# A change to a kernel

A Trainium2 kernel in raw Bass. Each change is traced through the code before it is run; then its result is given, and at the end why.

## The inputs

From the reference program:

~~~python
D_MODEL = 1024
BATCH = 1
SEQ = 512
DEPTH = 1
MIX_WIDTH = D_MODEL
HEAD_DIM = 64
N_HEADS = (MIX_WIDTH // 2) // HEAD_DIM
N_KV_HEADS = 2
ATTN_WIDTH = N_HEADS * HEAD_DIM
KV_WIDTH = N_KV_HEADS * HEAD_DIM
CONV_CH = MIX_WIDTH - ATTN_WIDTH
CONV_GROUPS = CONV_CH // HEAD_DIM
CONV_W = 31
IN_WIDTH = ATTN_WIDTH + 2 * KV_WIDTH + 2 * CONV_CH
Q_BLOCK = 128
GRID_W = 64
ROPE_THETA = 10000.0
ROPE_AXIS_DIM = HEAD_DIM // 2
N_KEYS = 128
N_EXPERTS = N_KEYS * N_KEYS
PEER_HEADS = 8
PEER_DQ = 256
PEER_TOPK = 16
TOKEN_CHUNK = 128
EPS = 1e-6
NORM_EPS = 1e-6
RWKV_HEAD = 64
RWKV_HEADS = D_MODEL // RWKV_HEAD
RWKV_DIM = RWKV_HEADS * RWKV_HEAD
DECAY_LORA = 64
ICLR_LORA = 64
GATE_LORA = 160
GN_EPS = 64e-5
RWKV_SPLIT = (RWKV_DIM, RWKV_DIM, RWKV_DIM, DECAY_LORA, ICLR_LORA, GATE_LORA)
RWKV_COLS = sum(RWKV_SPLIT)
NSA_HEAD = 64
NSA_HEADS = D_MODEL // NSA_HEAD
NSA_GROUPS = 4
NSA_HPG = NSA_HEADS // NSA_GROUPS
NSA_KV = NSA_GROUPS * NSA_HEAD
CMP_BLOCK = 32
SLC_BLOCK = 64
def setup_inputs(seed=0):
    out = dict(first_inputs(seed))
    for name, value in second_inputs(seed + 1).items():
        if name != "x":
            out[name + "_2"] = value
    return out
def setup_inputs(seed=0):
    import zlib
    import numpy as np
    out = dict(_drawn_inputs(seed))
    spreads = {}
    factors = {'q_norm_g': 7.224,
     'k_norm_g': 7.859,
     'conv_ln_b': 3.293,
     'rwkv_ln_b_2': 3.805,
     'cmp_pos_k_2': 8.0,
     'ffn_conv_b_2': 3.555}
    for name, (base, spread) in spreads.items():
        noise = np.random.default_rng([zlib.crc32(name.encode()), seed]).standard_normal(out[name].shape)
        drawn = base * np.exp(spread * noise) if base else spread * noise
        out[name] = __import__('jax').numpy.asarray(drawn.astype(out[name].dtype))
    for name, factor in factors.items():
        out[name] = (out[name] * factor).astype(out[name].dtype)
    return out
~~~

## The kernel

This version passes the check below. Parts that the changes do not touch are left out, as marked.

~~~python
import math
from contextlib import ExitStack
import numpy as np
import concourse.bass as bass
from concourse import mybir
F32 = mybir.dt.float32
BF16 = mybir.dt.bfloat16
U32 = mybir.dt.uint32
ALU = mybir.AluOpType
ACT = mybir.ActivationFunctionType
AX = mybir.AxisListType.X
P = 128
D = 1024
S = 512
NT = S // P
KD = D // P
# ... lines 17 to 19 left out
ATT = NH * HD
QKV = ATT + 2 * NKV * HD
CONV_CH = 512
KC = CONV_CH // P
TAPS = 31
PAD = (TAPS - 1) // 2
GRID_W = 64
# ... lines 27 to 32 stand in the diff
NSA_COLS = 2608
NSA_HEADS, NSA_G = 16, 4
GN_EPS = 64e-5
CMP_BLOCK, CMP_STRIDE = 32, 16
N_CMP = (S - CMP_BLOCK) // CMP_STRIDE + 1
D_FF = 2816
KF = D_FF // P
# ... lines 40 to 54 left out
def pairs(eng, lo, hi, body):
    n = (hi - lo) // 2
    if n > 1:
        with eng.Fori(0, n) as i:
            body(2 * i + lo, lo % 2, i + lo // 2)
            body(2 * i + (lo + 1), (lo + 1) % 2, i + (lo + 1) // 2)
        lo += 2 * n
    for c in range(lo, hi):
        body(c, c % 2, c // 2)
def at(step, least):
    return not isinstance(step, int) or step >= least
class Core:
    def __init__(self, nc, dram, ctx):
        self.nc, self.dram, self.ctx = nc, dram, ctx
        self.ps = ctx.enter_context(nc.psum_tensor("banks", [P, 8, 512], F32))
        self.sems = []
    def sb(self, name, shape, dt=F32):
        return self.ctx.enter_context(self.nc.sbuf_tensor(name, shape, dt))
    def sem(self, name):
        self.sems.append(self.nc.alloc_semaphore(name))
        return self.sems[-1]
# ... lines 76 to 82 left out
def load_constants(k):
    nc = k.nc
    k.cols = k.sb("cols", [P, N_COLUMNS])
    k.ident = k.sb("ident", [P, P])
    k.x = k.sb("x_tokens", [P, NT, D])
    k.xh = k.sb("act_hi", [P, KD, S], BF16)
    k.xl = k.sb("act_lo", [P, KD, S], BF16)
    loaded = k.sem("constants_loaded")
    with nc.Block() as block:
        @block.sync
        def _(sp):
            sp.dma_start(k.x[:], k.dram["x"].rearrange("(t p) d -> p t d", p=P)).then_inc(loaded, 16)
            sp.dma_start(k.cols[:], k.dram["cols"]).then_inc(loaded, 16)
            sp.dma_start(k.ident[:], k.dram["ident"]).then_inc(loaded, 16)
            sp.wait_ge(loaded, 48)
def normalize_to_columns(k, name, gain):
    nc, ps = k.nc, k.ps
    with ExitStack() as stage:
# ... lines 101 to 108 left out
        with nc.Block() as block:
            @block.scalar
            def _(act):
                for t in range(NT):
                    act.activation(xn[:, t, :], k.x[:, t, :], ACT.Square, accum_out=st[:, 0, t:t + 1]).then_inc(squares, 1)
                act.wait_ge(stats, 1)
                act.activation(st[:, 2, :], st[:, 1, :], ACT.Sqrt).then_inc(root, 1)
                for d in range(KD):
                    act.wait_ge(turned, d + 1)
                    act.activation(k.xh[:, d, :], ps[:, d, :], ACT.Copy, scale=k.col(gain, d)).then_inc(hi_done, 1)
# ... lines 119 to 132 left out
            def _(pe):
                for d in range(KD):
                    for t in range(NT):
                        if d == 0:
                            pe.wait_ge(scaled, t + 1)
                        last = pe.transpose(ps[:, d, t * P:(t + 1) * P], xn[:, t, d * P:(d + 1) * P], k.ident[:])
                    last.then_inc(turned, 1)
# ... lines 140 to 146 left out
def stream_product(k, name, runs, kt=KD, acts=None, helper=None, helper_frees=False, helper_waits=None, takes=4):
    nc, ps = k.nc, k.ps
# ... lines 149 to 154 left out
    with ExitStack() as stage:
# ... lines 156 to 167 left out
        taken = k.sem(f"{name}_bank_taken")
# ... lines 169 to 175 left out
        with nc.Block() as block:
            @block.sync
            def _(sp):
                def load(c, slot, turn, r, local):
                    if at(c, 2):
                        sp.wait_ge(lo_done, c + (QS - 2))
                    for a, src in r.source(local):
                        sp.dma_start(raw[:, slot, :, a:a + src.shape[-1]], src).then_inc(landed[slot], 16)
# ... lines 184 to 191 left out
            def _(act):
                def high(c, slot, turn, r, local):
                    if isinstance(c, int) and c == 0:
                        for q, rows in enumerate(quarters):
                            act.wait_ge(first_landed[q], 16 * pieces[0])
                            act.copy(wh[:, 0, rows, 0:r.width], raw[:, 0, rows, 0:r.width]).then_inc(hi_done, 1)
# ... lines 198 to 201 left out
                    act.copy(wh[:, slot, :, 0:r.width], raw[:, slot, :, 0:r.width]).then_inc(hi_done, 1)
                def help_chunk(c, slot, r, local):
                    for j in range(r.ops):
                        act.wait_ge(ready, 4 * c + (j + 1))
                        if helper_waits is not None:
                            helper_waits(act, taken, c, j)
# ... lines 208 to 216 left out
                def step(c, slot, turn, r, local):
                    high(c, slot, turn, r, local)
                    if isinstance(local, int) and local == 0:
                        before = runs[runs.index(r) - 1]
                        help_chunk(c - 1, 1 - slot, before, before.count - 1)
                    else:
                        help_chunk(c - 1, 1 - slot, r, local - 1)
# ... lines 224 to 228 left out
            def _(dve):
                def low(c, slot, r):
                    if isinstance(c, int) and c == 0:
                        for q, rows in enumerate(quarters):
                            dve.wait_ge(hi_done, q + 1)
                            dve.tensor_tensor(wl[:, 0, rows, 0:r.width], raw[:, 0, rows, 0:r.width],
                                              wh[:, 0, rows, 0:r.width], ALU.subtract).then_inc(lo_done, 1)
                        return
                    dve.wait_ge(hi_done, c + QS)
                    dve.tensor_tensor(wl[:, slot, :, 0:r.width], raw[:, slot, :, 0:r.width],
                                      wh[:, slot, :, 0:r.width], ALU.subtract).then_inc(lo_done, 1)
                def take_chunk(c, slot, r, local):
                    for j in range(r.ops):
# ... lines 242 to 246 left out
                        if last is not None:
                            last.then_inc(taken, 1)
                low(0, 0, runs[0])
                for r, s in zip(runs, starts):
                    def step(c, slot, turn, r=r, s=s):
                        low(c, slot, r)
                        take_chunk(c - 1, 1 - slot, r, c - 1 - s)
# ... lines 254 to 260 left out
            def _(pe):
                def rows_of_bank(slot, r, j, rows):
                    xh, xl = acts[j]
# ... lines 264 to 274 left out
                def product(c, slot, turn, r, local):
                    pe.wait_ge(lo_done, c + QS)
                    for j in range(r.ops):
                        if at(c, 2):
                            pe.wait_ge(helped if helper_frees else taken, 4 * c + (j - 7))
# ... lines 280 to 295 left out
def mix_heads_and_conv(k, qkv, ag):
    nc, ps = k.nc, k.ps
    NQK = NH + NKV
    with ExitStack() as stage:
        def sb(name, shape, dt=F32):
            return stage.enter_context(nc.sbuf_tensor(name, shape, dt))
# ... lines 302 to 331 left out
        expd = k.sem("att_exp")
# ... lines 333 to 347 left out
        with nc.Block() as block:
            @block.sync
            def _(sp):
                sp.dma_start(rope[:], k.dram["rope"].rearrange("(t p) c -> p t c", p=P)).then_inc(loaded, 16)
                sp.dma_start(gains[:], k.dram["qk_gains"]).then_inc(loaded, 16)
            @block.gpsimd
            def _(pool):
                pool.memset(hp[:, :, 0:PAD], 0.0)
                pool.memset(hp[:, :, PAD + S:], 0.0).then_inc(padded, 1)
            @block.vector
            def _(dve):
# ... lines 359 to 420 left out
                for c in range(4):
                    dve.wait_ge(att_hi, c + 1)
                    dve.tensor_tensor(k.xl[:, c, :], ps[:, c, :], k.xh[:, c, :], ALU.subtract).then_inc(att_lo, 1)
# ... lines 424 to 431 left out
                for t in range(NT):
                    dve.tensor_scalar(cv[:, t, :], ps[:, 4 + t, :], mv[:, t, 0:1], ln[:, 2, t:t + 1],
                                      ALU.subtract, ALU.mult).then_inc(conv_scaled, 1)
# ... lines 435 to 438 left out
            def _(act):
# ... lines 440 to 446 left out
                for c in range(2):
                    act.copy(kT[:, c, :], ps[:, 4 + c, :]).then_inc(qk_kept, 1)
                def exponent(u):
# ... lines 450 to 453 left out
                    act.activation(prob[:, u % 2, :], ps[:, u % 2, :], ACT.Exp, bias=negmax[:, t, h:h + 1],
                                   accum_out=rowsum[:, t, h:h + 1]).then_inc(expd, 1)
                def keep(u):
                    act.wait_ge(p_turned, u + 1)
                    if u >= 2:
                        act.wait_ge(summed, u - 1)
                    act.copy(probT[:, u % 2], ps[:, 2 + u % 2, :].rearrange("p (s t) -> p s t", t=P)).then_inc(p_kept, 1)
# ... lines 461 to 465 left out
                for c in range(4):
                    act.wait_ge(att_turned, c + 1)
                    act.copy(k.xh[:, c, :], ps[:, c, :]).then_inc(att_hi, 1)
                act.wait_ge(steps, DVE_LN_STEP)
                act.activation(ln[:, 1, :], ln[:, 0, :], ACT.Sqrt).then_inc(conv_root, 1)
                for c in range(KC):
# ... lines 472 to 475 left out
                    act.copy(k.xh[:, 4 + c, :], silu[:, c, :]).then_inc(conv_act, 1)
            @block.tensor
            def _(pe):
# ... lines 479 to 483 left out
                def score(u):
                    t, h = units[u]
                    pe.wait_ge(qk_kept, 6)
                    if u >= 2:
                        pe.wait_ge(expd, u - 1)
                    lo = HD * (h % 2)
                    pe.matmul(ps[:, u % 2, :], qT[lo:lo + HD, h // 2, t * P:(t + 1) * P],
                              kT[lo:lo + HD, h // 4, :], start=True, stop=True).then_inc(scored, 1)
                def turn(u):
                    pe.wait_ge(expd, u + 1)
# ... lines 494 to 498 left out
                def weigh(u):
# ... lines 500 to 508 left out
                score(0)
                for u in range(NU):
                    if u + 1 < NU:
                        score(u + 1)
                    turn(u)
                    if u >= 1:
                        weigh(u - 1)
                weigh(NU - 1)
                pe.wait_ge(normed, NT)
                for c in range(4):
                    for t in range(NT):
                        last = pe.transpose(ps[:, c, t * P:(t + 1) * P], att[:, t, c * P:(c + 1) * P], k.ident[:])
                    last.then_inc(att_turned, 1)
                pe.wait_ge(conv_done, KC * TAPS)
                for t in range(NT):
                    for c in range(KC):
                        last = pe.transpose(ps[:, 4 + t, c * P:(c + 1) * P], cv[:, c, t * P:(t + 1) * P], k.ident[:])
                    last.then_inc(conv_turned, 1)
                pe.wait_ge(conv_scaled, NT)
                for c in range(KC):
                    pe.wait_ge(att_lo, c + 1)
                    for t in range(NT):
                        last = pe.transpose(ps[:, c, t * P:(t + 1) * P], cv[:, t, c * P:(c + 1) * P], k.ident[:])
                    last.then_inc(conv_back, 1)
DVE_LN_STEP = 4 + 4 * NT + NT + NT + 2
def pick_experts(k, pq, sel):
    nc, ps = k.nc, k.ps
    NHH = 2 * PH
    with ExitStack() as stage:
        def sb(name, shape, dt=F32):
            return stage.enter_context(nc.sbuf_tensor(name, shape, dt))
        keys = sb("keys", [P, 2, NKEYS])
        iota16 = sb("iota16", [P, TOPK])
        sc = sb("key_scores", [P, 2, NHH, NKEYS])
        sc2 = sb("key_scores_rest", [P, NHH, NKEYS])
# ... lines 544 to 552 left out
        top = sb("pair_shifted", [P, PH, TOPK])
        ex = sb("pair_exp", [P, 2, PH, TOPK])
        tot = sb("pair_sum", [P, 2, PH])
        out = sb("picked", [P, 2, 3, PH * TOPK])
        loaded = k.sem("pick_loaded")
        scored = k.sem("keys_scored")
        kept = k.sem("keys_kept")
        steps = k.sem("pick_steps")
        sc_read = k.sem("keys_read")
        shifted = k.sem("pair_shifted_ready")
        expd = k.sem("pair_exp_ready")
# ... lines 564 to 595 stand in the diff
                    act.wait_ge(scored, t + 1)
                    if t >= 2:
# ... lines 598 to 616 stand in the diff
                def best_of(n, values, rest, best_v, best_i, turn):
                    def each(f):
                        for m in range(n):
                            last = f(m)
                        return last
                    turn(each(lambda m: dve.max(best_v[:, m, 0:8], values(m))))
                    each(lambda m: dve.max_index(best_i[:, m, 0:8], best_v[:, m, 0:8], values(m)))
# ... lines 624 to 626 left out
                def tile(t, slot, turn_no):
# ... lines 628 to 633 left out
                    dve.wait_ge(kept, t + 1)
# ... lines 635 to 641 left out
                    if at(t, 1):
                        dve.wait_ge(expd, t)
                    dve.tensor_tensor(top[:], best[:], best[:, :, 0:1].to_broadcast([P, PH, TOPK]),
                                      ALU.subtract).then_inc(shifted, 1)
# ... lines 646 to 649 left out
                    if at(t, 2):
                        dve.wait_ge(taken, t - 1)
# ... lines 652 to 660 left out
                    dve.wait_ge(expd, t + 1)
                    link(dve.tensor_reduce(tot[:, 0, :], ex[:, slot], AX, ALU.add))
                    link(dve.reciprocal(tot[:, 1, :], tot[:, 0, :]))
                    dve.tensor_tensor(out[:, slot, 2, :].rearrange("p (h k) -> p h k", k=TOPK), ex[:, slot],
# ... lines 665 to 669 left out
def spread_gates(k, sel):
    nc, ps = k.nc, k.ps
    NB = 8
    QUADS = TCH // 4
    with ExitStack() as stage:
        iota = stage.enter_context(nc.sbuf_tensor("iota", [P, NKEYS], F32))
        first = stage.enter_context(nc.sbuf_tensor("one_hot_first", [P, 2, NB, NKEYS], F32))
        second = stage.enter_context(nc.sbuf_tensor("one_hot_second", [P, 2, NB, NKEYS], F32))
# ... lines 678 to 684 left out
        kept = k.sem("quads_kept")
        stored = [k.sem(f"piece_stored{s}") for s in range(2)]
        with nc.Block() as block:
            @block.sync
            def _(sp):
                sp.dma_start(iota[:], k.dram["iota"]).then_inc(loaded, 16)
                def store(c, slot, turn):
                    sp.wait_ge(kept, QUADS * c + QUADS)
                    sp.dma_start(k.dram["gates"][bass.ds(c, 1)].rearrange("c p i t -> p (c i t)"),
                                 tab[:, slot].rearrange("p i t -> p (i t)")).then_inc(stored[slot], 16)
                pairs(sp, 0, S // TCH, store)
                for s in range(2):
                    sp.wait_ge(stored[s], 16 * (S // TCH // 2))
            @block.vector
            def _(dve):
                dve.wait_ge(loaded, 16)
                row = iota[:].unsqueeze(1).to_broadcast([P, NB, NKEYS])
                def hot(which, i):
                    return sel[:, which, bass.ds(NB * i, NB)].unsqueeze(2).to_broadcast([P, NB, NKEYS])
                def batch(i, slot, turn):
                    if at(i, 2):
                        dve.wait_ge(gates_on, i - 1)
                    dve.tensor_tensor(second[:, slot], row, hot(1, i), ALU.is_equal).then_inc(second_hot, 1)
                    if at(i, 2):
# ... lines 709 to 712 left out
                pairs(dve, 2, S // NB, batch)
            @block.gpsimd
            def _(pool):
                for i in range(S // NB):
# ... lines 717 to 720 left out
                    pool.tensor_tensor(gated[:, slot], second[:, slot],
                                       sel[:, 2, NB * i:NB * (i + 1)].unsqueeze(2).to_broadcast([P, NB, NKEYS]),
                                       ALU.mult).then_inc(gates_on, 1)
            @block.tensor
            def _(pe):
                def four_banks(i):
                    for b in range(8):
                        if at(i, 1):
                            pe.wait_ge(kept, 8 * i + (b - 7))
# ... lines 730 to 740 left out
            def _(act):
                def piece(c, slot, turn):
                    if at(c, 2):
                        act.wait_ge(stored[slot], 16 * turn)
                    for q in range(QUADS):
                        act.wait_ge(spread, TCH * c + (4 * q + 4))
                        act.copy(tab[:, slot, :, 4 * q:4 * q + 4].rearrange("p i t -> p t i"),
                                 ps[:, q % 8, :].rearrange("p (t i) -> p t i", i=NKEYS)).then_inc(kept, 1)
                piece(0, 0, 0)
                piece(1, 1, 0)
                pairs(act, 2, S // TCH, piece)
# ... lines 752 to 757 stand in the diff
        u_raw = sb("u_raw", [P, GROUP, KD, P])
        v_raw = sb("v_raw", [P, GROUP, D])
        uh = sb("u_hi", [P, 2, KD, P], BF16)
        ul = sb("u_lo", [P, 2, KD, P], BF16)
        vh = sb("v_hi", [P, 2, GROUP, D], BF16)
# ... lines 763 to 774 stand in the diff
        v_lo = k.sem("v_lo_done")
        h_ready = k.sem("h_ready")
        ge_done = k.sem("gelu_done")
        g_done = k.sem("gated_f32")
        w_hi = k.sem("gated_hi_done")
        w_lo = k.sem("gated_lo_done")
# ... lines 781 to 787 stand in the diff
            @block.gpsimd
            def _(pool):
# ... lines 790 to 802 stand in the diff
                                     ).then_inc(v_landed[j], 16)
                        if j == 0:
                            if at(g, 2):
                                sp.wait_ge(g_done, GROUP * g - GROUP)
# ... lines 807 to 815 stand in the diff
                    if is_past(i):
                        return
                    act.wait_ge(u_landed[j % GROUP], 16 * g + 16)
# ... lines 819 to 840 stand in the diff
                    if is_past(i):
                        return
                    dve.wait_ge(u_hi, i + 1)
                    dve.tensor_tensor(ul[:, j % 2], u_raw[:, j % GROUP], uh[:, j % 2], ALU.subtract).then_inc(u_lo, 1)
                def add_out(g):
# ... lines 846 to 863 stand in the diff
                        if j == 0 and at(g, 2):
                            dve.wait_ge(o_ready, 8 * g - 8)
                        dve.tensor_copy(wh[:, slot, j, :], gh[:, j % 2, :]).then_inc(w_hi, 1)
# ... lines 867 to 890 stand in the diff
                                m = pe.matmul(ps[:, j, :], u[:, j % 2, d, :], x[:, d, :],
                                              start=(d == 0 and n == 0), stop=(d == KD - 1 and n == 2))
                        m.then_inc(h_ready, 1)
                def weigh(g, slot):
                    pe.wait_ge(w_lo, GROUP * g + GROUP)
                    for d in range(KD):
                        if at(g, 1) or d >= 4:
                            pe.wait_ge(o_added, 8 * g + (d - 3))
                        cols = slice(d * P, (d + 1) * P)
                        for j in range(GROUP):
                            for n, (v, w) in enumerate(((vh, wh), (vh, wl), (vl, wh))):
# ... lines 902 to 913 stand in the diff
    turned = k.sem("acc_turned")
    with nc.Block() as block:
        @block.tensor
        def _(pe):
            for t in range(NT):
                for h in range(2):
                    for c in range(4):
                        last = pe.transpose(ps[:, 2 * t + h, c * P:(c + 1) * P],
                                            acc[:, 4 * h + c, t * P:(t + 1) * P], k.ident[:])
                    last.then_inc(turned, 1)
        @block.vector
        def _(dve):
            for t in range(NT):
                for h in range(2):
                    dve.wait_ge(turned, 2 * t + h + 1)
                    cols = slice(h * 512, (h + 1) * 512)
                    dve.tensor_tensor(k.x[:, t, cols], ps[:, 2 * t + h, :], k.x[:, t, cols], ALU.add)
# ... lines 931 to 940 left out
            def _(sp):
                sp.dma_start(rows[:], k.dram[gain].unsqueeze(0).to_broadcast([P, D])).then_inc(loaded, 16)
            @block.scalar
            def _(act):
                for t in range(NT):
                    act.activation(tmp[:, t, :], src[:, t, :], ACT.Square, accum_out=st[:, 0, t:t + 1]).then_inc(squares, 1)
                act.wait_ge(steps, 1)
                act.activation(st[:, 2, :], st[:, 1, :], ACT.Sqrt).then_inc(root, 1)
# ... lines 949 to 1001 left out
def rwkv_projection(k, z):
# ... lines 1003 to 1005 left out
    with ExitStack() as stage:
        shifted = stage.enter_context(nc.sbuf_tensor("z_shifted", [P, 2, S + 1], F32))
# ... lines 1008 to 1010 left out
            def _(dve):
                dve.memset(shifted[:, :, 0:1], 0.0)
                dve.tensor_scalar(rest, k.cols[:, mu:mu + RZ], -1.0, 1.0, ALU.mult, ALU.add).then_inc(made, 1)
                ka = COLUMN_AT["rwkv_k_a_2"]
                dve.tensor_scalar(k.one_less[:, RZ:RZ + KD], k.cols[:, ka:ka + KD], -1.0, 1.0, ALU.mult, ALU.add)
# ... lines 1016 to 1029 left out
        def waits(act, taken, c, j):
            if at(c, 1) or j >= 2:
                act.wait_ge(taken, 4 * c + (j - 1))
        w = k.dram["w_in_2"]
        full = Chunks(6, 512, True, weight_columns(w, 0, 512), take)
        last = Chunks(1, RW_COLS - 3072, True, weight_columns(w, 3072, RW_COLS - 3072), take_last, ops=3)
        full.helper, last.helper = helper, helper_last
# ... lines 1037 to 1040 left out
        def _(act):
            act.activation(z[0:64, 24, :], z[0:64, 24, :], ACT.Tanh)
            act.activation(z[:, 25, :], z[:, 25, :], ACT.Sigmoid)
            act.activation(z[0:32, 26, :], z[0:32, 26, :], ACT.Sigmoid)
# ... lines 1045 to 1087 left out
    def wait(self, part, engine, j, name, before=0):
# ... lines 1089 to 1092 left out
    turn(0, 0, invert=True, chain=False, prepare=True)
# ... lines 1094 to 1096 left out
def rwkv_heads(k, z, oh, ol):
    nc, ps = k.nc, k.ps
# ... lines 1099 to 1101 left out
    with ExitStack() as stage:
        def sb(name, shape, dt=F32):
            return stage.enter_context(nc.sbuf_tensor(name, shape, dt))
# ... lines 1105 to 1156 left out
        with nc.Block() as block:
            @block.sync
            def _(sp):
# ... lines 1160 to 1169 left out
                sp.wait_ge(sems["chain", "tensor"], len(names) * KD)
# ... lines 1171 to 1173 left out
            def _(pool):
                pool.memset(ones[:], 1.0)
                pool.memset(fac2[:], 1.0)
                pool.memset(G2[0], 0.0).then_inc(cleared, 1)
                pool.wait_ge(spilled, 16)
                pool.memset(G2[1], 0.0).then_inc(cleared, 1)
            @block.vector
            def _(dve):
# ... lines 1182 to 1235 left out
                early = {1: square_root_argument, 3: decay_sums, 4: key_rate, 5: unit_keys, 6: keys_and_rates}
# ... lines 1237 to 1375 left out
            def _(act):
# ... lines 1377 to 1408 left out
                early = {1: weights, 2: decay_in, 3: rate, 4: root, 5: decays}
# ... lines 1410 to 1505 left out
            def _(pe):
# ... lines 1507 to 1524 left out
                early = {1: decay_in, 2: rate_in, 3: norm, 4: gate}
# ... lines 1526 to 1682 left out
def nsa_compress(k, ckv, kc, vblk):
    nc, ps = k.nc, k.ps
    with ExitStack() as stage:
        def sb(name, shape):
            return stage.enter_context(nc.sbuf_tensor(name, shape, F32))
# ... lines 1688 to 1695 left out
        loaded, cleared, summed, biased, hidden, spread, second, kept = [
# ... lines 1697 to 1699 left out
            def _(sp):
                sp.dma_start(pos[:], k.dram["cmp_pos"]).then_inc(loaded, 16)
                for n, name in enumerate(("cmp_w1_k", "cmp_w1_v")):
                    sp.dma_start(w1[:, n], k.dram[name].rearrange("(j p) h -> p j h", p=P)).then_inc(landed[n], 16)
                for n, name in enumerate(("cmp_w2_k", "cmp_w2_v")):
                    for half in range(2):
                        sp.dma_start(w2[:, n, half, :], k.dram[name]).then_inc(loaded, 16)
            @block.gpsimd
            def _(pool):
                pool.memset(hid[:], 0.0)
                pool.memset(vblk[:], 0.0).then_inc(cleared, 1)
# ... lines 1711 to 1747 left out
            def _(act):
                act.wait_ge(cleared, 1)
                for n in range(2):
                    act.wait_ge(biased, n + 1)
                    act.activation(hid[:, n, :, 0:N_CMP], ps[:, n, 0:NSA_G * N_CMP].rearrange("p (g n) -> p g n", g=NSA_G),
                                   ACT.Gelu_apprx_tanh, bias=bias[:, n:n + 1]).then_inc(hidden, 1)
def nsa_compressed_attention(k, q, kc, vblk, gl, gates, ob):
    nc, ps = k.nc, k.ps
    H = NSA_HEADS
    with ExitStack() as stage:
        def sb(name, shape):
            return stage.enter_context(nc.sbuf_tensor(name, shape, F32))
        tabs = sb("cmp_tables", [P, NT, 2, S])
        sc = sb("cmp_scores", [P, 2, H, 32])
        ex = sb("cmp_exp", [P, 2, H, 32])
        st = sb("cmp_stats", [P, 4, H])
        pT = sb("cmp_prob_t", [P, 2, NSA_G, P])
        loaded, scored, steps, shifted, expd, weighted, turned, kept, out = [
# ... lines 1766 to 1768 left out
        with nc.Block() as block:
            @block.sync
            def _(sp):
                sp.dma_start(tabs[:], k.dram["cmp_tables"]).then_inc(loaded, 16)
            @block.tensor
            def _(pe):
                def score(t):
# ... lines 1776 to 1837 left out
            def _(act):
                act.activation(gates[:], gl[:], ACT.Sigmoid).then_inc(gated, 1)
                for t in range(NT):
                    act.wait_ge(shifted, t + 1)
                    if t >= 2:
                        act.wait_ge(turned, t - 1)
                    act.activation(ex[:, t % 2], sc[:, t % 2], ACT.Exp).then_inc(expd, 1)
# ... lines 1845 to 1847 left out
                    act.copy(pT[:, t % 2], ps[:, 4, :].rearrange("p (g t) -> p g t", t=P)).then_inc(kept, 1)
def nsa_causal_attention(k, q, ks, kw, v2, gates, ob):
    nc, ps = k.nc, k.ps
    H = NSA_HEADS
    units = [(t, g, h, b) for t in range(NT) for g in range(2) for h in range(8) for b in range(2)]
    NU = len(units)
    with ExitStack() as stage:
        def sb(name, shape):
            return stage.enter_context(nc.sbuf_tensor(name, shape, F32))
# ... lines 1857 to 1868 left out
        loaded, biased, scored, shifted, expd, turned, kept, summed, steps, merged = [
            k.sem(f"nsa_{s}") for s in ("loaded", "biased", "scored", "shifted", "expd", "turned", "kept", "summed", "steps", "merged")]
# ... lines 1871 to 1873 left out
        with nc.Block() as block:
            @block.sync
            def _(sp):
                sp.dma_start(dist[:], k.dram["distance"]).then_inc(loaded, 16)
            @block.tensor
            def _(pe):
                def score(u):
                    t, g, h, b = units[u]
                    head = 8 * g + h
                    if u >= 2:
                        pe.wait_ge(shifted, u - 1)
# ... lines 1885 to 1888 left out
                def turn(u):
                    t = units[u][0]
                    pe.wait_ge(expd, u + 1)
# ... lines 1892 to 1896 left out
                def weigh(u):
# ... lines 1898 to 1919 left out
            def _(act):
                def exponent(u):
                    t, g, h, b = units[u]
                    gi = 2 * t + g
                    act.wait_ge(shifted, u + 1)
# ... lines 1925 to 1928 left out
                    act.activation(prob[:, u % 2, 0:keys(t)], sc[:, u % 2, 0:keys(t)], ACT.Exp, bias=mx[:, u % 2, 0:1],
                                   scale=-1.0, accum_out=tot[:, gi % 2, b, h:h + 1]).then_inc(expd, 1)
                def keep(u):
                    t = units[u][0]
                    act.wait_ge(turned, u + 1)
                    if u >= 2:
                        act.wait_ge(summed, u - 1)
                    act.copy(pTh[:, u % 2, 0:t + 1, :], ps[:, 2 + u % 2, 0:keys(t)].rearrange("p (s t) -> p s t", t=P)
                             ).then_inc(kept, 1)
                act.copy(vh[:], v2[:]).then_inc(v_high, 1)
# ... lines 1939 to 1944 left out
            def _(dve):
# ... lines 1946 to 1973 left out
                dve.tensor_tensor(vl[:], v2[:], vh[:], ALU.subtract).then_inc(v_low, 1)
                def keep_low(u):
                    t = units[u][0]
                    dve.wait_ge(kept, u + 1)
                    if u >= 2:
                        dve.wait_ge(summed, u - 1)
                    dve.tensor_tensor(pTl[:, u % 2, 0:t + 1, :], ps[:, 2 + u % 2, 0:keys(t)].rearrange("p (s t) -> p s t", t=P),
                                      pTh[:, u % 2, 0:t + 1, :], ALU.subtract).then_inc(kept_low, 1)
                for u, (t, g, h, b) in enumerate(units):
                    if u >= 2:
                        dve.wait_ge(expd, u - 1)
                    dve.wait_ge(scored, u + 1)
                    n = keys(t)
                    dve.tensor_tensor_reduce(sc[:, u % 2, 0:n], ps[:, u % 2, 0:n],
                                             bias[:, 8 * g + h, S - n:], -1.0, 3.0e38, ALU.add, ALU.min,
                                             mx[:, u % 2, 0:1]).then_inc(shifted, 1)
# ... lines 1990 to 1995 left out
def tokens_to_parts(k, name, src, hi, lo):
    nc, ps = k.nc, k.ps
    turned, high = k.sem(f"{name}_turned"), k.sem(f"{name}_high")
    with nc.Block() as block:
        @block.tensor
        def _(pe):
            for d in range(KD):
                for t in range(NT):
                    last = pe.transpose(ps[:, d, t * P:(t + 1) * P], src[:, t, d * P:(d + 1) * P], k.ident[:])
                last.then_inc(turned, 1)
        @block.scalar
        def _(act):
            for d in range(KD):
                act.wait_ge(turned, d + 1)
                act.copy(hi[:, d, :], ps[:, d, :]).then_inc(high, 1)
        @block.vector
        def _(dve):
            for d in range(KD):
                dve.wait_ge(high, d + 1)
                dve.tensor_tensor(lo[:, d, :], ps[:, d, :], hi[:, d, :], ALU.subtract)
def merge_branches(k, oa, ob, mh, ml):
    nc = k.nc
    with ExitStack() as stage:
# ... lines 2019 to 2030 left out
        def waits(act, taken, c, j):
            if j == 0 and at(c, 1):
                act.wait_ge(taken, c)
# ... lines 2034 to 2048 left out
def feed_forward(k, ph, pl):
    nc = k.nc
    with ExitStack() as stage:
# ... lines 2052 to 2059 left out
            def _(dve):
                dve.memset(zin[:, :, 0:2], 0.0)
# ... lines 2062 to 2067 left out
        def waits(act, taken, c, j):
            if j < 2 and at(c, 1):
                act.wait_ge(taken, 4 * c + (j - 3))
            if j >= 2:
                act.wait_ge(taken, 4 * c + (j - 1))
# ... lines 2073 to 2097 left out
def block_two(k):
    nc = k.nc
    normalize_to_columns(k, "mix_pre", "norm_mix_pre_2")
    with ExitStack() as mixing:
        def sb(name, shape, dt=F32, stage=mixing):
            return stage.enter_context(nc.sbuf_tensor(name, shape, dt))
# ... lines 2104 to 2193 left out
def lay_out(inputs):
# ... lines 2195 to 2199 left out
    arrays = {
# ... lines 2201 to 2204 left out
        "u": f["peer_u"].reshape(NKEYS, NKEYS, KD, P).transpose(1, 3, 2, 0),
        "v": f["peer_v"].reshape(NKEYS, NKEYS, D),
# ... lines 2207 to 2212 left out
def shape_tables():
# ... lines 2214 to 2219 left out
    return {
        "rope": np.concatenate([cos, sin], axis=1).astype(np.float32),
        "ident": np.eye(P, dtype=np.float32),
# ... lines 2223 to 2239 left out
        def _(sp):
            sp.dma_start(k.dram["out"].rearrange("(t p) d -> p t d", p=P), k.x[:]).then_inc(stored, 16)
            sp.wait_ge(stored, 16)
def kernel(**inputs):
    import concourse.bacc as bacc
    from concourse.bass_utils import run_bass_kernel_spmd
    nc = bacc.Bacc("TRN2", target_bir_lowering=False, num_devices=1)
    arrays = lay_out(inputs)
# ... lines 2248 to 2253 stand in the diff
    result = run_bass_kernel_spmd(nc, [{f"in_{n}": a for n, a in arrays.items()}], core_ids=[0])
    return result.results[0]["out"].reshape(1, S, D)
~~~

## The check

Each version is built for the chip and then run in the instruction-level simulator with its race detector on. The run must end, and the outputs must be finite and agree with the reference within bounds. A version can fail by a data race, a semaphore race, a deadlock, NaN or inf, wrong values, a read of memory that it has not written, or a refusal by the build. The simulator fills memory that was never written with NaN and refuses most reads of bytes that still belong to an earlier tile.

## Change 1, to the kernel above

~~~diff
--- before.py
+++ after.py
@@ -27,6 +27,7 @@
 ROPE_THETA = 10000.0
 PH, TOPK, NKEYS = 8, 16, 128
 GROUP = 4
+EARLY = 36
 TCH = 64
 RH = 16
 RW_COLS = 3360
@@ -564,32 +565,78 @@
         picked = k.sem("picked_ready")
         turned = k.sem("picked_turned")
         taken = k.sem("picked_taken")
+        PER_TILE = EARLY // NT
+        u_raw = sb("early_u_raw", [P, 4, KD, P])
+        uh = sb("early_u_hi", [P, 2, KD, P], BF16)
+        ul = sb("early_u_lo", [P, 2, KD, P], BF16)
+        ge = sb("early_gelu_columns", [P, 4, S])
+        u_landed = [k.sem(f"early_u_landed{n}") for n in range(4)]
+        ge_stored = [k.sem(f"early_gelu_stored{n}") for n in range(4)]
+        u_hi = k.sem("early_u_hi_done")
+        u_lo = k.sem("early_u_lo_done")
+        h_ready = k.sem("early_h_ready")
+        ge_done = k.sem("early_gelu_done")
         with nc.Block() as block:
             @block.sync
             def _(sp):
                 sp.dma_start(keys[:], k.dram["keys"].rearrange("h p n -> p h n")).then_inc(loaded, 16)
                 sp.dma_start(iota16[:], k.dram["iota"][:, 0:TOPK]).then_inc(loaded, 16)
+                def load(i):
+                    if i >= 4:
+                        sp.wait_ge(u_lo, i - 3)
+                    sp.dma_start(u_raw[:, i % 4], k.dram["u"][i:i + 1].rearrange("i p c n -> p (i c) n")
+                                 ).then_inc(u_landed[i % 4], 16)
+                for i in range(4):
+                    load(i)
+                for i in range(EARLY):
+                    sp.wait_ge(ge_done, i + 1)
+                    sp.dma_start(k.dram["early_gelu"][:, i, :], ge[:, i % 4, :]).then_inc(ge_stored[i % 4], 16)
+                    if i + 4 < EARLY:
+                        load(i + 4)
+                for n in range(4):
+                    sp.wait_ge(ge_stored[n], 16 * (EARLY // 4))
+            @block.gpsimd
+            def _(pool):
+                for i in range(EARLY):
+                    pool.wait_ge(u_hi, i + 1)
+                    if i >= 2:
+                        pool.wait_ge(h_ready, i - 1)
+                    pool.tensor_tensor(ul[:, i % 2], u_raw[:, i % 4], uh[:, i % 2], ALU.subtract).then_inc(u_lo, 1)
             @block.tensor
             def _(pe):
                 pe.wait_ge(loaded, 32)
                 def score(t):
+                    if t >= 1:
+                        pe.wait_ge(kept, t)
                     if t >= 2:
                         pe.wait_ge(taken, t - 1)
                     for hh in range(NHH):
-                        last = pe.matmul(ps[:, 4 * (t % 2) + hh // 4, (hh % 4) * P:(hh % 4 + 1) * P],
+                        last = pe.matmul(ps[:, hh // 4, (hh % 4) * P:(hh % 4 + 1) * P],
                                          pq[:, hh, t * P:(t + 1) * P], keys[:, hh % 2, :], start=True, stop=True)
                     last.then_inc(scored, 1)
                 def turn(t):
                     pe.wait_ge(picked, t + 1)
+                    if t + 1 < NT:
+                        pe.wait_ge(kept, t + 2)
                     for n in range(3):
-                        last = pe.transpose(ps[:, 4 * (t % 2), n * P:(n + 1) * P], out[:, t % 2, n, :], k.ident[:])
+                        last = pe.transpose(ps[:, 0, n * P:(n + 1) * P], out[:, t % 2, n, :], k.ident[:])
                     last.then_inc(turned, 1)
+                def column(i):
+                    pe.wait_ge(u_lo, i + 1)
+                    if i >= 4:
+                        pe.wait_ge(ge_done, i - 3)
+                    for d in range(KD):
+                        for n, (u, x) in enumerate(((uh, k.xh), (uh, k.xl), (ul, k.xh))):
+                            m = pe.matmul(ps[:, 4 + i % 4, :], u[:, i % 2, d, :], x[:, d, :],
+                                          start=(d == 0 and n == 0), stop=(d == KD - 1 and n == 2))
+                    m.then_inc(h_ready, 1)
                 score(0)
-                score(1)
                 for t in range(NT):
+                    for n in range(PER_TILE):
+                        column(PER_TILE * t + n)
+                        if n == 3 and t + 1 < NT:
+                            score(t + 1)
                     turn(t)
-                    if t + 2 < NT:
-                        score(t + 2)
             @block.scalar
             def _(act):
                 def keep(t):
@@ -598,19 +645,35 @@
                         act.wait_ge(sc_read, t - 1)
                     for b in range(4):
                         last = act.copy(sc[:, t % 2, 4 * b:4 * b + 4, :],
-                                        ps[:, 4 * (t % 2) + b, :].rearrange("p (h n) -> p h n", n=NKEYS))
+                                        ps[:, b, :].rearrange("p (h n) -> p h n", n=NKEYS))
                     last.then_inc(kept, 1)
+                def u_high(i):
+                    if i >= EARLY:
+                        return
+                    act.wait_ge(u_landed[i % 4], 16 * (i // 4 + 1))
+                    if i >= 2:
+                        act.wait_ge(h_ready, i - 1)
+                    act.copy(uh[:, i % 2], u_raw[:, i % 4]).then_inc(u_hi, 1)
+                def gelu(i):
+                    act.wait_ge(h_ready, i + 1)
+                    if i >= 4:
+                        act.wait_ge(ge_stored[i % 4], 16 * (i // 4))
+                    act.activation(ge[:, i % 4, :], ps[:, 4 + i % 4, :], ACT.Gelu_apprx_tanh).then_inc(ge_done, 1)
                 keep(0)
+                u_high(0)
+                u_high(1)
                 for t in range(NT):
-                    if t + 1 < 2:
-                        keep(t + 1)
-                    act.wait_ge(shifted, t + 1)
-                    act.activation(ex[:, t % 2], top[:], ACT.Exp).then_inc(expd, 1)
+                    for n in range(PER_TILE):
+                        gelu(PER_TILE * t + n)
+                        u_high(PER_TILE * t + n + 2)
+                        if n == 3 and t + 1 < NT:
+                            keep(t + 1)
+                        if n == PER_TILE - 3:
+                            act.wait_ge(shifted, t + 1)
+                            act.activation(ex[:, t % 2], top[:], ACT.Exp).then_inc(expd, 1)
                     act.wait_ge(turned, t + 1)
                     act.copy(sel[:, :, t * P:(t + 1) * P],
-                             ps[:, 4 * (t % 2), 0:3 * P].rearrange("p (n t) -> p n t", t=P)).then_inc(taken, 1)
-                    if 2 <= t + 2 < NT:
-                        keep(t + 2)
+                             ps[:, 0, 0:3 * P].rearrange("p (n t) -> p n t", t=P)).then_inc(taken, 1)
             @block.vector
             def _(dve):
                 dve.wait_ge(loaded, 32)
@@ -752,6 +815,7 @@
 def run_experts(k, acc):
     nc, ps = k.nc, k.ps
     NG = NKEYS // GROUP
+    G0 = EARLY // GROUP
     with ExitStack() as stage:
         def sb(name, shape, dt=F32):
             return stage.enter_context(nc.sbuf_tensor(name, shape, dt))
@@ -763,12 +827,14 @@
         vl = sb("v_lo", [P, 2, GROUP, D], BF16)
         gate = sb("gate_group", [P, 2, S // TCH, GROUP, TCH])
         ge = sb("gelu", [P, 2, S])
+        ge_in = sb("gelu_early_group", [P, 2, GROUP, S])
         gh = sb("gated", [P, 2, S])
         wh = sb("gated_hi", [P, 2, GROUP, S], BF16)
         wl = sb("gated_lo", [P, 2, GROUP, S], BF16)
         u_landed = [k.sem(f"u_landed{j}") for j in range(GROUP)]
         v_landed = [k.sem(f"v_landed{j}") for j in range(GROUP)]
         g_landed = [k.sem(f"g_landed{s}") for s in range(2)]
+        ge_landed = [k.sem(f"gelu_landed{s}") for s in range(2)]
         u_hi = k.sem("u_hi_done")
         u_lo = k.sem("u_lo_done")
         v_hi = k.sem("v_hi_done")
@@ -781,7 +847,7 @@
         o_ready = k.sem("out_ready")
         o_added = k.sem("out_added")
         zeroed = k.sem("acc_zeroed")
-        N = NKEYS
+        N = NKEYS - EARLY
         def is_past(i):
             return isinstance(i, int) and i >= N
         with nc.Block() as block:
@@ -790,13 +856,15 @@
                 pool.memset(acc[:], 0.0).then_inc(zeroed, 1)
             @block.sync
             def _(sp):
-                def load(g, slot, turn):
+                def load_u(g, j):
+                    sp.dma_start(u_raw[:, j], k.dram["u"][bass.ds(GROUP * g + j, 1)].rearrange("i p c n -> p (i c) n")
+                                 ).then_inc(u_landed[j], 16)
+                def load(g, slot, turn, early):
                     for j in range(GROUP):
                         i = GROUP * g + j
-                        if at(g, 1):
-                            sp.wait_ge(u_lo, i - (GROUP - 1))
-                        sp.dma_start(u_raw[:, j], k.dram["u"][bass.ds(i, 1)].rearrange("i p c n -> p (i c) n")
-                                     ).then_inc(u_landed[j], 16)
+                        if not early and not (isinstance(g, int) and g == G0):
+                            sp.wait_ge(u_lo, i - (GROUP - 1 + EARLY))
+                            load_u(g, j)
                         if at(g, 1):
                             sp.wait_ge(v_lo, i - (GROUP - 1))
                         sp.dma_start(v_raw[:, j], k.dram["v"][:, bass.ds(i, 1), :].rearrange("p i d -> p (i d)")
@@ -807,9 +875,16 @@
                             sp.dma_start(gate[:, slot].rearrange("p c i t -> p c (i t)"),
                                          k.dram["gates"][:, :, bass.ds(GROUP * g, GROUP), :].rearrange("c p i t -> p c (i t)")
                                          ).then_inc(g_landed[slot], 16)
-                load(0, 0, 0)
-                load(1, 1, 0)
-                pairs(sp, 2, NG, load)
+                            if early:
+                                sp.dma_start(ge_in[:, slot], k.dram["early_gelu"][:, bass.ds(GROUP * g, GROUP), :]
+                                             ).then_inc(ge_landed[slot], 16)
+                load(0, 0, 0, True)
+                for j in range(GROUP):
+                    load_u(G0, j)
+                load(1, 1, 0, True)
+                pairs(sp, 2, G0, lambda g, slot, turn: load(g, slot, turn, True))
+                load(G0, G0 % 2, G0 // 2, False)
+                pairs(sp, G0 + 1, NG, lambda g, slot, turn: load(g, slot, turn, False))
             @block.scalar
             def _(act):
                 def u_high(i, j, g):
@@ -819,22 +894,26 @@
                     if at(i, 2):
                         act.wait_ge(h_ready, i - 1)
                     act.copy(uh[:, j % 2], u_raw[:, j % GROUP]).then_inc(u_hi, 1)
-                def group(g, slot, turn):
+                def group(g, slot, turn, early):
                     for j in range(GROUP):
-                        i = GROUP * g + j
-                        act.wait_ge(h_ready, i + 1)
-                        if at(i, 2):
-                            act.wait_ge(g_done, i - 1)
-                        act.activation(ge[:, j % 2, :], ps[:, j, :], ACT.Gelu_apprx_tanh).then_inc(ge_done, 1)
-                        u_high(i + 2, j + 2, g + (1 if j + 2 >= GROUP else 0))
+                        if not early:
+                            i = GROUP * g + (j - EARLY)
+                            act.wait_ge(h_ready, i + 1)
+                            if at(i, 2):
+                                act.wait_ge(g_done, GROUP * g + (j - 1))
+                            act.activation(ge[:, j % 2, :], ps[:, j, :], ACT.Gelu_apprx_tanh).then_inc(ge_done, 1)
+                            u_high(i + 2, j + 2, g - G0 + (1 if j + 2 >= GROUP else 0))
                         act.wait_ge(v_landed[j], 16 * g + 16)
                         if j == 0 and at(g, 2):
                             act.wait_ge(o_ready, 8 * g - 8)
                         act.copy(vh[:, slot, j, :], v_raw[:, j, :]).then_inc(v_hi, 1)
+                group(0, 0, 0, True)
                 u_high(0, 0, 0)
                 u_high(1, 1, 0)
-                group(0, 0, 0)
-                pairs(act, 1, NG, group)
+                group(1, 1, 0, True)
+                pairs(act, 2, G0, lambda g, slot, turn: group(g, slot, turn, True))
+                group(G0, G0 % 2, G0 // 2, False)
+                pairs(act, G0 + 1, NG, lambda g, slot, turn: group(g, slot, turn, False))
             @block.vector
             def _(dve):
                 def u_low(i, j):
@@ -846,18 +925,22 @@
                     for d in range(KD):
                         dve.wait_ge(o_ready, 8 * g + (d + 1))
                         dve.tensor_tensor(acc[:, d, :], ps[:, 4 + d % 4, :], acc[:, d, :], ALU.add).then_inc(o_added, 1)
-                def group(g, slot, turn):
+                def group(g, slot, turn, early):
                     for j in range(GROUP):
                         i = GROUP * g + j
                         if j == 0:
                             dve.wait_ge(g_landed[slot], 16 * turn + 16)
-                        dve.wait_ge(ge_done, i + 1)
+                        if early and j == 0:
+                            dve.wait_ge(ge_landed[slot], 16 * turn + 16)
+                        if not early:
+                            dve.wait_ge(ge_done, i - (EARLY - 1))
                         if at(i, 2):
                             dve.wait_ge(w_lo, i - 1)
                         dve.tensor_tensor(gh[:, j % 2, :].rearrange("p (c t) -> p c t", t=TCH),
-                                          ge[:, j % 2, :].rearrange("p (c t) -> p c t", t=TCH),
+                                          (ge_in[:, slot, j, :] if early else ge[:, j % 2, :]).rearrange("p (c t) -> p c t", t=TCH),
                                           gate[:, slot, :, j, :], ALU.mult).then_inc(g_done, 1)
-                        u_low(i + 2, j + 2)
+                        if not early:
+                            u_low(i - (EARLY - 2), j + 2)
                         dve.wait_ge(v_hi, i + 1)
                         dve.tensor_tensor(vl[:, slot, j, :], v_raw[:, j, :], vh[:, slot, j, :], ALU.subtract).then_inc(v_lo, 1)
                         dve.wait_ge(g_done, i + 1)
@@ -867,24 +950,27 @@
                         dve.wait_ge(w_hi, i + 1)
                         dve.tensor_tensor(wl[:, slot, j, :], gh[:, j % 2, :], wh[:, slot, j, :], ALU.subtract).then_inc(w_lo, 1)
                 dve.wait_ge(zeroed, 1)
+                group(0, 0, 0, True)
                 u_low(0, 0)
                 u_low(1, 1)
-                group(0, 0, 0)
-                def step(g, slot, turn):
-                    group(g, slot, turn)
+                def step(g, slot, turn, early):
+                    group(g, slot, turn, early)
                     if at(g, 2):
                         dve.wait_ge(o_added, 8 * g - 8)
                     add_out(g - 1)
-                pairs(dve, 1, NG, step)
+                step(1, 1, 0, True)
+                pairs(dve, 2, G0, lambda g, slot, turn: step(g, slot, turn, True))
+                step(G0, G0 % 2, G0 // 2, False)
+                pairs(dve, G0 + 1, NG, lambda g, slot, turn: step(g, slot, turn, False))
                 dve.wait_ge(o_added, 8 * (NG - 1))
                 add_out(NG - 1)
             @block.tensor
             def _(pe):
                 def score(g, slot):
                     for j in range(GROUP):
-                        i = GROUP * g + j
+                        i = GROUP * g + (j - EARLY)
                         pe.wait_ge(u_lo, i + 1)
-                        if at(g, 1):
+                        if at(g, G0 + 1):
                             pe.wait_ge(ge_done, i - (GROUP - 1))
                         for d in range(KD):
                             for n, (u, x) in enumerate(((uh, k.xh), (uh, k.xl), (ul, k.xh))):
@@ -902,12 +988,13 @@
                                 m = pe.matmul(ps[:, 4 + d % 4, :], v[:, slot, j, cols], w[:, slot, j, :],
                                               start=(j == 0 and n == 0), stop=(j == GROUP - 1 and n == 2))
                         m.then_inc(o_ready, 1)
-                score(0, 0)
+                weigh(0, 0)
+                pairs(pe, 1, G0 - 1, lambda g, slot, turn: weigh(g, slot))
                 def step(g, slot, turn):
                     score(g, slot)
                     weigh(g - 1, 1 - slot)
-                step(1, 1, 0)
-                pairs(pe, 2, NG, step)
+                step(G0, G0 % 2, G0 // 2)
+                pairs(pe, G0 + 1, NG, step)
                 weigh(NG - 1, (NG - 1) % 2)
 def add_columns(k, acc):
     nc, ps = k.nc, k.ps
@@ -2248,6 +2335,7 @@
     dram = {n: nc.dram_tensor(f"in_{n}", a.shape, mybir.dt.from_np(a.dtype), kind="ExternalInput").ap()
             for n, a in arrays.items()}
     dram["gates"] = nc.dram_tensor("gate_tables", (S // TCH, NKEYS, NKEYS, TCH), F32, kind="Internal").ap()
+    dram["early_gelu"] = nc.dram_tensor("early_gelu", (P, EARLY, S), F32, kind="Internal").ap()
     dram["kept_x"] = nc.dram_tensor("kept_x", (S, D), F32, kind="Internal").ap()
     dram["out"] = nc.dram_tensor("out", (S, D), F32, kind="ExternalOutput").ap()
     build(nc, dram)
~~~

### Trace

1. Hunks in diff order.
   - `EARLY = 36`: hence `PER_TILE` = 9, `G0` = 9, and in `run_experts` `N` = 92.
   - `pick_experts`: four new buffers (`u_raw`, `uh`, `ul`, `ge`) and twelve semaphores; sync loads and stores, a Pool block, PE `column(i)` on banks 4 to 7, scores moved to banks 0 to 3, transposes to bank 0, ACT `u_high`/`gelu` interleaved with `keep` and exp.
   - `run_experts`: `ge_in`, `ge_landed`; sync, ACT, DVE and PE streams split into early groups 0..8 and late groups 9..31, with new `pairs` ranges.
   - `kernel`: DRAM tensor `early_gelu` (P, 36, S).

2. Early buffers in `pick_experts`. `load(i)` for i >= 4 waits `u_lo` >= i-3, so Pool has finished `u_raw` slot i%4 for i-4; `u_lo` follows `u_hi`, so ACT's read is done too. `u_high(i)` waits `u_landed[i % 4]` >= 16*(i//4+1): i=0 needs 16, i=4 needs 32, i=35 needs 144, and nine loads per slot give 144. Slot `uh[i%2]` is rewritten after `h_ready` >= i-1, which is column i-2 complete; that column waited for Pool's read. `ul` has the same wait on Pool. Pool touches SBUF only. These close.

3. `ge` and the stores. `gelu(i)` waits `ge_stored[i % 4]` >= 16*(i//4), so two stores on one semaphore are never in flight together. The final sync waits ask 16*9 = 144 from nine stores each, so `early_gelu` has landed when the block ends, before `run_experts` reads it. All 36 rows are written. Closed.

4. PSUM in `pick_experts`. `column(i)` writes bank 4 + i%4 after `ge_done` >= i-3, that is, after gelu(i-4). Scores: score(1) waits `kept` 1; score(2) waits `kept` 2 and `taken` 1. turn(0) waits `kept` 2, so keep(1) has left bank 0. Is bank 0 still being read when turn(3) writes it? turn(3) has no `taken` 3 wait. However, column(35) waits `ge_done` 32, incremented by gelu(31), which ACT issues after the copy that gives `taken` 3. The Trainium skill states that ScalarE's queue is strict FIFO. turn(3) also follows `picked` 4, and the DVE tile needs `expd` 4, another later ACT instruction. The suspicion closes on that order.

5. Could the interleaving in `pick_experts` stall? At t=0: ACT does gelu(0..3), u_high up to 5, then keep(1) waits `scored` 2; PE issues score(1) right after column(3), needing `kept` 1, already given. At n=6 ACT waits `shifted` 1, which DVE reaches from `kept` 1 alone. u_high(10) at n=8 needs `h_ready` 9 (column 8). Then ACT waits `turned` 1; PE turn(0) needs `picked` 1 and `kept` 2. At t=1 keep(2) waits `sc_read` 1, from tile 0. At t=3 u_high(36) and u_high(37) return, because i is a Python int there. No stall.

6. Sync stream of `run_experts`. load(0) issues v, gate and `ge_in`; `load_u(G0, j)` fills u slots with experts 36..39; load(1), then `pairs(sp, 2, G0, ...)` covers 2..7 in the Fori and 8 as an int. Refilling `ge_in[slot]` waits `g_done` >= 4g-4, which is every multiply of group g-2. load(9) skips u. From g=10, `load_u` waits `u_lo` >= i-39: at g=10, j=0 that is 1. Each `u_landed[j]` therefore receives loads for g = 9..31, 23 of them: a final value of 16*23 = 368.

7. PE. weigh(0), then 1..6 looped, 7, then step(9) = score(9), weigh(8, 0). score at g=9, j=0 waits `u_lo` 1; at g=10, j=0 it waits `ge_done` 1, freeing bank 0. `pairs(pe, 10, 32)` runs 10..31, then weigh(31, 1). PE has no past-the-end call.

8. ACT in group 9 (ints). j=0: i=0, `h_ready` 1; u_high(2, 2, 0) waits `u_landed[2]` 16. j=2: i=2, `g_done` 37, which is expert 36's multiply, matching `ge` slot 0; then u_high(4, 4, 1) waits `u_landed[0]` 32, the load of group 10, gated by `u_lo` 1. j=3 waits `u_landed[1]` 32; sync first passes v_lo 37 and g_done 36, both reachable. DVE matches: `u_low(i - 34)` is u_low(2) at i=36, and `ge_done` 1. These close.

9. Middle trip: group 20, j=0, i=44: u_high(46, 2, 11) waits `u_landed[2]` >= 192; slot 2 is loaded for g = 9..20, twelve times, 192. Correct.

10. Last trip: what stops the look-ahead `u_high(i + 2, ...)` after expert N-1 = 91? Only `is_past`, which is `isinstance(i, int) and i >= N`; it is False for a loop expression. In the old code `pairs(act, 1, NG, group)` had n = 31//2 = 15, looped over 1..30, and ran 31 as a Python int, so the test worked.
   The new call is `pairs(act, G0 + 1, NG, ...)`: lo=10, hi=32, n=11, and the Fori bodies are 2i+10 and 2i+11, so i=10 runs groups 30 and 31. Then lo = 32 and the remainder loop is empty. Group 31 runs with symbolic g, and `is_past` cannot return True.

11. Values there. At g=31, j=2: i = 124 + (2-36) = 90. The call is u_high(92, 4, 31-9+1 = 23). Its first wait is `act.wait_ge(u_landed[j % GROUP], 16 * g + 16)`: slot 0, 16*23+16 = 384. By step 6 `u_landed[0]` ends at 368, since sync's last load is group 31. ACT stops for ever, before `act.copy(vh[:, slot, j, :], ...)` for j=2 of the last group.

12. Consequences. `v_hi` stays at 126. DVE has the same fault: `pairs(dve, G0 + 1, NG, ...)` also loops 10..31, so at i=126 `u_low(92, 4)` waits `u_hi` >= 93, while ACT delivered 92. DVE never produces the last `w_lo` values, PE's weigh(31, 1) waits `w_lo` 128 for ever, and the block never ends. No other increment of `u_landed[0]` is printed, and the semaphore belongs to this stage alone.

13. Remaining places. `run_experts` buffers grow by `ge_in`, 2*4*512*4 = 16 KiB, bringing the listed buffers to 128 KiB; with x, xh, xl and acc (48 KiB) that is 176 KiB plus the columns and identity, below about 208 KiB. `pick_experts` grows by 32 KiB; part of its list is left out, so that total cannot be formed. `lambda g, slot, turn` forms match `body(c, c % 2, c // 2)`. DVE reads `ge_in` after `ge_landed[slot]` >= 16*turn+16, five loads on slot 0 and four on slot 1; correct.

14. Weighing: data and PSUM orderings hold where printed. The one fault is the lost tail guard: late ranges now have an even count, so the last group is never an int, and ACT waits for 384 on a semaphore that tops out at 368. It occurs on every schedule, after finite correct work. The forecast is a hang in `run_experts`, with ACT and DVE both asking for a 93rd late expert.

Verdict before the run: it deadlocks (chance of passing: 3 in 100).

### Result

The version deadlocked.

~~~text
DeadlockException: Deadlock detected!
simulate(): machine quiescent with 30 timeline(s) still parked — deadlock:
  core 0 I-6135: parked on SemWait { wait: SyncWait { sync_type: semaphore, id: 201, ant_name: Some("u_landed0"), wait_mode: sem_ge_reg, wait_value: None, wait_reg: Some("Activation_tmp_6132") }, receive_overhead_ns: 4 }
  core 0 I-6726: parked on SemWait { wait: SyncWait { sync_type: semaphore, id: 213, ant_name: Some("u_hi_done"), wait_mode: sem_ge_reg, wait_value: None, wait_reg: Some("DVE_tmp_6723") }, receive_overhead_ns: 7 }
  core 0 I-7926: parked on SemWait { wait: SyncWait { sync_type: semaphore, id: 223, ant_name: Some("out_added"), wait_mode: sem_ge_reg, wait_value: None, wait_reg: Some("PE_tmp_7923") }, receive_overhead_ns: 29 }
  core 0 I-8102: parked on SemWait { wait: SyncWait {
~~~

## Trying a fix

Steps 10 to 12 found it: ACT is parked on `u_landed0` (384 asked, 368 reached), DVE on `u_hi_done`; PE's `out_added` wait follows. The message is cut after I-8102. Group 31 must reach `is_past` as an int in the ACT and DVE streams, the only callers.

~~~diff
--- before.py
+++ after.py
@@ -914,5 +914,6 @@
                 pairs(act, 2, G0, lambda g, slot, turn: group(g, slot, turn, True))
                 group(G0, G0 % 2, G0 // 2, False)
-                pairs(act, G0 + 1, NG, lambda g, slot, turn: group(g, slot, turn, False))
+                pairs(act, G0 + 1, NG - 1, lambda g, slot, turn: group(g, slot, turn, False))
+                group(NG - 1, (NG - 1) % 2, (NG - 1) // 2, False)
             @block.vector
             def _(dve):
@@ -962,5 +963,6 @@
                 pairs(dve, 2, G0, lambda g, slot, turn: step(g, slot, turn, True))
                 step(G0, G0 % 2, G0 // 2, False)
-                pairs(dve, G0 + 1, NG, lambda g, slot, turn: step(g, slot, turn, False))
+                pairs(dve, G0 + 1, NG - 1, lambda g, slot, turn: step(g, slot, turn, False))
+                step(NG - 1, (NG - 1) % 2, (NG - 1) // 2, False)
                 dve.wait_ge(o_added, 8 * (NG - 1))
                 add_out(NG - 1)
~~~

Both loops now cover groups 10 to 29, and 30 and 31 run as ints, so experts 92 and 93 return at `is_past`. `u_landed[0]` is asked for at most 368, and the increments still match sync and PE. No buffer or semaphore is added, only unrolled instructions. The remaining risk is a race or a wrong value in the last groups or later stages, which the deadlock hid; the printed waits show none. Chance of passing: 90 in 100.

The patched version passed the check.

The pass confirms that the block ends once group 31 runs as an int on ACT and DVE, and that no race or wrong value lay hidden behind the deadlock; the patched version was not run on a chip. The patch cures the fault: experts 92 and 93 are no longer asked for, and no order is added. It gives up no overlap and no part of the change. The two hunks were tested only together. No other printed call of `is_past` needs mending.

## Why change 1 failed

The rule comes from the code: `is_past` can return True only for a Python int, and `pairs` passes ints only for trips outside its register loop. Before the change, `pairs(act, 1, NG, group)` held an odd count of 31 groups, and so did DVE's, so group 31 was an int on both. On a chip (not run) the waits could not be met either, so it would hang.

The trace in hindsight. The forecast of a deadlock was right, and step 10 decided it.

Step 12 errs on PE: "PE's weigh(31, 1) waits `w_lo` 128 for ever". PE does not get that far. `step(31)` calls `weigh(30)` first; its `w_lo` 124 is met, but at d = 4 it waits `o_added` 8 * 30 + 1 = 241. DVE has made 240, since `add_out(30)` comes after the group where it stops. The message accordingly shows PE on `out_added`.

Steps 4 and 5 lean in part on the left-out `pick_experts` DVE lines. The first run already shows that this stage did not stop, since the machine parked in `run_experts`. The pass leaves no doubt about the space total that step 13 could not form.

To carry over. When a change moves the bounds of a loop helper that runs its odd last trip as a Python int, check which trips still run as ints, because a look-ahead guard testing `isinstance(i, int)` does nothing inside the register loop.
